# Attention score masking for the selected-block and window branches, with the softmax weight pipeline re-timed across the engines

A Trainium2 kernel in raw Bass, reviewed for correctness before it was run.

## The reference

~~~python
import jax, jax.numpy as jnp
from jax import lax
import numpy as np
D_MODEL = 1024
BATCH = 1
SEQ = 1024
DEPTH = 1
BRANCH_WIDTH = D_MODEL // 2
HEAD_DIM = 64
N_BRANCH = 4
CONV_WIDTH_A = BRANCH_WIDTH
CONV_K = 3
NSA_HEADS = BRANCH_WIDTH // HEAD_DIM
NSA_KV_GROUPS = 2
NSA_REP = NSA_HEADS // NSA_KV_GROUPS
NSA_WIDTH = NSA_HEADS * HEAD_DIM
KV_WIDTH = NSA_KV_GROUPS * HEAD_DIM
CMP_BLOCK = 32
CMP_STRIDE = 16
SLC_BLOCK = 64
SLC_TOPN = 16
WIN = 512
Q_BLOCK = 128
NEG = -1e30
FORCE = 1e6
POOL_WINDOWS = (2, 4, 8, 16)
POOL_GROUPS = len(POOL_WINDOWS)
POOL_GROUP_DIM = BRANCH_WIDTH // POOL_GROUPS
POOL_WIDTH = BRANCH_WIDTH
SGU_CHUNK = 128
SGU_GROUPS = 4
SGU_WIDTH = BRANCH_WIDTH
SGU_GROUP_DIM = SGU_WIDTH // SGU_GROUPS
D_FF = 2816
FF_CONV_K = 3
RMS_EPS = 1e-6
IN_SPLITS = (CONV_WIDTH_A, CONV_WIDTH_A, CONV_WIDTH_A, NSA_WIDTH, 6 * KV_WIDTH, 3 * NSA_HEADS,
             POOL_WIDTH, 2 * SGU_WIDTH, N_BRANCH * D_MODEL)
N_IN = sum(IN_SPLITS)
kernel_name = 'hybrid_gated_parallel_mixer'
def rms_norm(x, g, eps=RMS_EPS):
    xf = x.astype(jnp.float32)
    y = xf * lax.rsqrt(jnp.mean(xf * xf, axis=-1, keepdims=True) + eps)
    return (y * g.astype(jnp.float32)).astype(x.dtype)
def causal_dwconv(x, w):
    k, s = w.shape[0], x.shape[1]
    xp = jnp.pad(x, ((0, 0), (k - 1, 0), (0, 0)))
    return sum(w[j] * xp[:, j:j + s] for j in range(k))
def split_columns(z):
    offs, acc = [], 0
    for n in IN_SPLITS[:-1]:
        acc += n
        offs.append(acc)
    return jnp.split(z, offs, axis=-1)
def overlap_matrix(n_cmp, n_slc):
    cs = np.arange(n_cmp) * CMP_STRIDE
    ce = cs + CMP_BLOCK
    ss = np.arange(n_slc) * SLC_BLOCK
    se = ss + SLC_BLOCK
    ov = np.minimum(ce[:, None], se[None]) - np.maximum(cs[:, None], ss[None])
    return np.clip(ov, 0, None).astype(np.float32) / CMP_BLOCK
def nsa_mixer(q, kv, gates, qk_g, cmp_pe, cmp_w1, cmp_w2):
    b, s, _ = q.shape
    g_, r_, dk = NSA_KV_GROUPS, NSA_REP, HEAD_DIM
    q = rms_norm(q.reshape(b, s, g_, r_, dk), qk_g[0])
    kv = kv.reshape(b, s, 6, g_, dk)
    k_c, v_c, k_s, v_s, k_w, v_w = [kv[:, :, i] for i in range(6)]
    n_cmp = (s - CMP_BLOCK) // CMP_STRIDE + 1
    cidx = np.arange(n_cmp)[:, None] * CMP_STRIDE + np.arange(CMP_BLOCK)[None]
    def compress(t, j):
        blk = t[:, cidx] + cmp_pe[j][None, None, :, None, :]
        flat = blk.transpose(0, 1, 3, 2, 4).reshape(b, n_cmp, g_, CMP_BLOCK * dk)
        return jax.nn.silu(flat @ cmp_w1[j]) @ cmp_w2[j]
    kc = rms_norm(compress(k_c, 0), qk_g[1])
    vc = compress(v_c, 1)
    c_end = jnp.asarray(cidx[:, -1])
    n_slc = s // SLC_BLOCK
    top_n = min(SLC_TOPN, n_slc)
    ks = rms_norm(k_s, qk_g[2]).reshape(b, n_slc, SLC_BLOCK, g_, dk).transpose(0, 3, 1, 2, 4)
    vs = v_s.reshape(b, n_slc, SLC_BLOCK, g_, dk).transpose(0, 3, 1, 2, 4)
    ov = jnp.asarray(overlap_matrix(n_cmp, n_slc))
    pad = ((0, 0), (WIN, 0), (0, 0), (0, 0))
    kw = jnp.pad(rms_norm(k_w, qk_g[3]), pad)
    vw = jnp.pad(v_w, pad)
    scale = HEAD_DIM ** -0.5
    bi = jnp.arange(b)[:, None, None, None]
    gi = jnp.arange(g_)[None, None, :, None]
    jblk = jnp.arange(n_slc)
    def block(i):
        start = i * Q_BLOCK
        qb = lax.dynamic_slice_in_dim(q, start, Q_BLOCK, axis=1)
        t = start + jnp.arange(Q_BLOCK)
        sc = jnp.einsum('bqgrd,bngd->bqgrn', qb, kc).astype(jnp.float32) * scale
        cval = c_end[None, :] <= t[:, None]
        pc = jax.nn.softmax(jnp.where(cval[None, :, None, None, :], sc, NEG), axis=-1)
        pc = pc * jnp.any(cval, axis=-1)[None, :, None, None, None]
        o_c = jnp.einsum('bqgrn,bngd->bqgrd', pc.astype(vc.dtype), vc)
        imp = jnp.einsum('bqgrn,nj->bqgj', pc, ov)
        jt = (t // SLC_BLOCK)[:, None]
        future = jblk[None, :] > jt
        forced = (jblk[None, :] == 0) | (jblk[None, :] == jt) | (jblk[None, :] == jt - 1)
        imp = jnp.where(forced[None, :, None, :], FORCE, jnp.where(future[None, :, None, :], NEG, imp))
        _, idx = lax.top_k(imp, top_n)
        ksel = ks[bi, gi, idx].reshape(b, Q_BLOCK, g_, top_n * SLC_BLOCK, dk)
        vsel = vs[bi, gi, idx].reshape(b, Q_BLOCK, g_, top_n * SLC_BLOCK, dk)
        kpos = (idx[..., None] * SLC_BLOCK + jnp.arange(SLC_BLOCK)).reshape(b, Q_BLOCK, g_, top_n * SLC_BLOCK)
        ss_ = jnp.einsum('bqgrd,bqgkd->bqgrk', qb, ksel).astype(jnp.float32) * scale
        smask = (kpos <= t[None, :, None, None])[:, :, :, None, :]
        ps = jax.nn.softmax(jnp.where(smask, ss_, NEG), axis=-1)
        o_s = jnp.einsum('bqgrk,bqgkd->bqgrd', ps.astype(vsel.dtype), vsel)
        kwb = lax.dynamic_slice_in_dim(kw, start, Q_BLOCK + WIN, axis=1)
        vwb = lax.dynamic_slice_in_dim(vw, start, Q_BLOCK + WIN, axis=1)
        kp = start - WIN + jnp.arange(Q_BLOCK + WIN)
        wmask = (kp[None, :] <= t[:, None]) & (kp[None, :] > t[:, None] - WIN) & (kp[None, :] >= 0)
        sw = jnp.einsum('bqgrd,bkgd->bqgrk', qb, kwb).astype(jnp.float32) * scale
        pw = jax.nn.softmax(jnp.where(wmask[None, :, None, None, :], sw, NEG), axis=-1)
        o_w = jnp.einsum('bqgrk,bkgd->bqgrd', pw.astype(vwb.dtype), vwb)
        return o_c, o_s, o_w
    o_c, o_s, o_w = lax.map(block, jnp.arange(s // Q_BLOCK))
    def unblock(o):
        return o.transpose(1, 0, 2, 3, 4, 5).reshape(b, s, NSA_HEADS, dk)
    gt = jax.nn.sigmoid(gates.reshape(b, s, NSA_HEADS, 3))
    o = gt[..., 0:1] * unblock(o_c) + gt[..., 1:2] * unblock(o_s) + gt[..., 2:3] * unblock(o_w)
    return o.reshape(b, s, NSA_WIDTH)
def pool_mixer(p, w_pool, scale):
    b, s, c = p.shape
    maxw = max(POOL_WINDOWS)
    cs = jnp.pad(jnp.cumsum(p.astype(jnp.float32), axis=1), ((0, 0), (maxw, 0), (0, 0)))
    cnt = jnp.arange(1, s + 1).astype(jnp.float32)
    groups = []
    for gi, w in enumerate(POOL_WINDOWS):
        c0, c1 = gi * POOL_GROUP_DIM, (gi + 1) * POOL_GROUP_DIM
        wsum = cs[:, maxw:, c0:c1] - cs[:, maxw - w:maxw - w + s, c0:c1]
        groups.append(wsum / jnp.minimum(cnt, float(w))[None, :, None])
    pooled = jnp.concatenate(groups, axis=-1).astype(p.dtype) - p
    y = jnp.einsum('bsgc,gcd->bsgd', pooled.reshape(b, s, POOL_GROUPS, POOL_GROUP_DIM), w_pool)
    return y.reshape(b, s, c) * scale
def spatial_gating(z, norm_g, w_s, b_s):
    b, s, _ = z.shape
    z = jax.nn.gelu(z, approximate=False)
    u, v = jnp.split(z, 2, axis=-1)
    v = rms_norm(v, norm_g).reshape(b, s // SGU_CHUNK, SGU_CHUNK, SGU_GROUPS, SGU_GROUP_DIM)
    w = w_s * jnp.tril(jnp.ones((SGU_CHUNK, SGU_CHUNK), w_s.dtype))
    mixed = jnp.einsum('gts,bnsgc->bntgc', w, v) + b_s.T[None, None, :, :, None]
    return u * mixed.reshape(b, s, SGU_WIDTH)
def setup_inputs(seed: int = 0) -> dict:
    key = jax.random.key(seed)
    k = jax.random.split(key, 20)
    f32 = jnp.float32
    nrm = lambda kk, shape: jax.random.normal(kk, shape, f32)
    L = DEPTH
    return {
        'x': nrm(k[0], (BATCH, SEQ, D_MODEL)),
        'norm1_g': 1.0 + 0.1 * nrm(k[1], (L, D_MODEL)),
        'w_in': nrm(k[2], (L, D_MODEL, N_IN)) * D_MODEL ** -0.5,
        'conv_a_w': nrm(k[3], (L, CONV_K, CONV_WIDTH_A)) * CONV_K ** -0.5,
        'qk_norm_g': 1.0 + 0.1 * nrm(k[4], (L, 4, HEAD_DIM)),
        'cmp_pe': 0.5 * nrm(k[5], (L, 2, CMP_BLOCK, HEAD_DIM)),
        'cmp_w1': nrm(k[6], (L, 2, CMP_BLOCK * HEAD_DIM, HEAD_DIM)) * (CMP_BLOCK * HEAD_DIM) ** -0.5,
        'cmp_w2': nrm(k[7], (L, 2, HEAD_DIM, HEAD_DIM)) * HEAD_DIM ** -0.5,
        'pool_w': nrm(k[8], (L, POOL_GROUPS, POOL_GROUP_DIM, POOL_GROUP_DIM)) * POOL_GROUP_DIM ** -0.5,
        'pool_scale': 1.0 + 0.1 * nrm(k[9], (L, POOL_WIDTH)),
        'sgu_norm_g': 1.0 + 0.1 * nrm(k[10], (L, SGU_WIDTH)),
        'sgu_w': nrm(k[11], (L, SGU_GROUPS, SGU_CHUNK, SGU_CHUNK)) * SGU_CHUNK ** -0.5,
        'sgu_b': 1.0 + 0.1 * nrm(k[12], (L, SGU_GROUPS, SGU_CHUNK)),
        'w_branch': nrm(k[13], (L, N_BRANCH, BRANCH_WIDTH, D_MODEL)) * BRANCH_WIDTH ** -0.5,
        'w_o': nrm(k[14], (L, D_MODEL, D_MODEL)) * D_MODEL ** -0.5,
        'norm2_g': 1.0 + 0.1 * nrm(k[15], (L, D_MODEL)),
        'w_up': nrm(k[16], (L, D_MODEL, 2 * D_FF)) * D_MODEL ** -0.5,
        'conv_ff_w': nrm(k[17], (L, FF_CONV_K, D_FF)) * FF_CONV_K ** -0.5,
        'w_down': nrm(k[18], (L, D_FF, D_MODEL)) * D_FF ** -0.5,
    }
def reference(x, norm1_g, w_in, conv_a_w, qk_norm_g, cmp_pe, cmp_w1, cmp_w2, pool_w, pool_scale,
              sgu_norm_g, sgu_w, sgu_b, w_branch, w_o, norm2_g, w_up, conv_ff_w, w_down):
    b, s, d = x.shape
    for l in range(DEPTH):
        h = rms_norm(x, norm1_g[l])
        a_b, a_c, a_x, q, kv, nsa_g, pool_in, sgu_in, merge_g = split_columns(h @ w_in[l])
        out_a = a_b * causal_dwconv(a_c * a_x, conv_a_w[l])
        out_b = nsa_mixer(q, kv, nsa_g, qk_norm_g[l], cmp_pe[l], cmp_w1[l], cmp_w2[l])
        out_c = pool_mixer(pool_in, pool_w[l], pool_scale[l])
        out_d = spatial_gating(sgu_in, sgu_norm_g[l], sgu_w[l], sgu_b[l])
        gm = jax.nn.sigmoid(merge_g.reshape(b, s, N_BRANCH, d))
        merged = (gm[:, :, 0] * (out_a @ w_branch[l, 0]) + gm[:, :, 1] * (out_b @ w_branch[l, 1])
                  + gm[:, :, 2] * (out_c @ w_branch[l, 2]) + gm[:, :, 3] * (out_d @ w_branch[l, 3]))
        x = x + merged @ w_o[l]
        h2 = rms_norm(x, norm2_g[l])
        gate, up = jnp.split(h2 @ w_up[l], 2, axis=-1)
        x = x + (jax.nn.silu(causal_dwconv(gate, conv_ff_w[l])) * up) @ w_down[l]
    return x
_drawn_inputs = setup_inputs
def setup_inputs(seed=0):
    import zlib
    import numpy as np
    out = dict(_drawn_inputs(seed))
    spreads = {}
    factors = {'qk_norm_g': 8.0, 'sgu_norm_g': 2.76}
    for name, (base, spread) in spreads.items():
        noise = np.random.default_rng([zlib.crc32(name.encode()), seed]).standard_normal(out[name].shape)
        drawn = base * np.exp(spread * noise) if base else spread * noise
        out[name] = __import__('jax').numpy.asarray(drawn.astype(out[name].dtype))
    for name, factor in factors.items():
        out[name] = (out[name] * factor).astype(out[name].dtype)
    return out
~~~

## The kernel before

This version passed the check below.

Parts that the change does not touch are left out, as marked.

~~~python
from contextlib import ExitStack
import numpy as np
import concourse.bass as bass
from concourse import mybir
ALU = mybir.AluOpType
ACT = mybir.ActivationFunctionType
F32 = mybir.dt.float32
F32R = mybir.dt.float32r
BF16 = mybir.dt.bfloat16
AX = mybir.AxisListType.X
P = 128
S = 1024
DM = 1024
BW = 512
HD = 64
GROUPS = 2
REP = 4
CMP_STRIDE = 16
CMP_BLOCK = 32
WIN = 512
D_FF = 2816
EPS = 1e-6
NEG = -1e30
POOL_WINDOWS = (2, 4, 8, 16)
TT = S // P
KT = DM // P
BK = BW // P
FT = D_FF // P
HALF = 512
NCMP = (S - CMP_BLOCK) // CMP_STRIDE + 1
CW = NCMP + 1
L16 = CMP_BLOCK // 2
KV = GROUPS * HD
COL_Q = 3 * BW
COL_KV = COL_Q + BW
COL_GATE = COL_KV + 6 * KV
COL_POOL = COL_GATE + 3 * GROUPS * REP
COL_SGU = COL_POOL + BW
COL_MERGE = COL_SGU + 2 * BW
QW = REP * HD
GW = 3 * REP
PW = QW + 6 * HD + GW
SPLITS = 7
SPLIT_ORDER = (6, 0, 2, 3, 1, 4, 5)
POOL_SPLITS = (4, 5)
SPLIT_DMAS = {c: 2 if 2 <= c < 6 else 1 for c in SPLIT_ORDER}
CHAIN_TURN = 8 * TT + 11 + 2 * 3 * TT + 1
C_CA = 0
C_CF = C_CA + 3 * BK
C_PS = C_CF + 3 * FT
CHAN = C_PS + BK
SBUF_BASE = 16512
KB = 1024
class Chain:
# ... lines 55 to 64 left out
    def wait(self):
        self.eng.wait_ge(self.sem, self.base + self.n)
    def link(self, ins):
        self.mark(ins)
        self.wait()
STAGES = (("merge1", 16, 16), ("conv", 12, 12), ("merge0", 16, 16), ("v", 4, 0), ("pool", 4, 4), ("merge2", 16, 16),
          ("u", 4, 4), ("merge3", 16, 16), ("wo", 8, 0), ("ff", 2 * FT, 2 * FT))
PIECE = {name: sum(n for _, n, _ in STAGES[:i]) for i, (name, _, _) in enumerate(STAGES)}
CHUNK = {name: sum(n for _, _, n in STAGES[:i]) for i, (name, _, _) in enumerate(STAGES)}
def after(eng, semaphore, base, n):
    if n > 0:
        eng.wait_ge(semaphore, base + n)
TILE_ORDER = list(range(TT - 1, -1, -1))
COMPRESS = (3, 6, 10)
def attention_tasks():
# ... lines 80 to 85 left out
    return tasks
def attention_pieces(keys):
    pieces = []
    for c in range(0, keys, HALF):
# ... lines 90 to 94 left out
LAG = 3
LEAD = 12
RING = 4
MAXIMA = 4
def attention_slots(tasks):
    units = [(n, j) for n, t in enumerate(tasks) for j in range(t[4])]
    pieces = [(n,) + p for n, t in enumerate(tasks) for p in attention_pieces(t[3])]
    first_unit = [units.index((n, 0)) for n in range(len(tasks))]
    last_unit = [first_unit[n] + tasks[n][4] - 1 for n in range(len(tasks))]
    slots, at = [], 0
    for u in range(len(units) + LAG + 4):
        slot = dict(n=u, pieces=[], unit=None, values=None, turn=None, sum=None, final=None, evacuate=None)
        ahead = units[min(u, len(units) - 1)][0] + MAXIMA - 1
        while at < len(pieces) and pieces[at][0] <= ahead and (tasks[pieces[at][0]][1] != "cmp" or u > COMPRESS[2]) and (
                first_unit[pieces[at][0]] <= u + 3 or at <= u + LEAD and len(slot["pieces"]) < 2):
            slot["pieces"].append((at,) + pieces[at])
            at += 1
        if u < len(units):
            slot["unit"] = (u,) + units[u]
        if LAG <= u < len(units) + LAG:
            slot["values"] = (u - LAG,) + units[u - LAG]
        for n, last in enumerate(last_unit):
            if last + LAG == u:
                slot["evacuate"] = n
            if last + LAG + 1 == u:
                slot["turn"] = n
            if last + LAG + 2 == u and n % 3 == 2:
                slot["sum"] = n // 3
            if last + LAG + 3 == u and n % 3 == 2:
                slot["final"] = n // 3
        slots.append(slot)
    assert at == len(pieces)
    return slots, last_unit, len(units), len(pieces)
def build(nc, x, norm1_g, w_in, conv_a_w, qk_norm_g, cmp_pe, cmp_w1, cmp_w2, pool_w, pool_scale,
          sgu_norm_g, sgu_w, sgu_b, w_branch, w_o, norm2_g, w_up, conv_ff_w, w_down, out):
    tasks = attention_tasks()
    slots, last_unit, UNITS, PIECES = attention_slots(tasks)
    NT = len(tasks)
    piece_end = [0] * NT
    for slot in slots:
        for at, n, *_ in slot["pieces"]:
            piece_end[n] = at + 1
    wide = [n for n, t in enumerate(tasks) if t[3] > HALF]
    both_at, BOTH = {n: k for k, n in enumerate(wide)}, len(wide)
    BRANCH = {"cmp": 0, "slc": 1, "win": 2}
    with ExitStack() as ctx:
        def place(name, at_kb, shape, dt):
            return nc.alloc_sbuf_tensor_at(name, shape, dt, offset=SBUF_BASE + int(at_kb * KB))
        def sem(name):
            return ctx.enter_context(nc.semaphore(name))
        actT_h = place("actT_h", 0, [P, KT, S], F32R)
        actT_l = place("actT_l", 32, [P, KT, S], F32R)
        outb_h = place("outb_h", 64, [P, BK, S], F32R)
        outb_l = place("outb_l", 80, [P, BK, S], F32R)
        x_in = place("x_in", 64, [P, TT, DM], F32)
        w1 = place("w1", 72, [P, 2, L16, HD], F32)
        kcT = place("kcT", 88, [P, 2, S], F32)
        raw = place("raw", 96, [P, 2, 1024], F32)
        kv_raw = place("kv_raw", 190, [P, 4, 12 * HD], F32)
        wp_h = place("wp_h", 104, [P, KT, PW], F32R)
        wp_l = place("wp_l", 104 + KT * PW * 4 / KB, [P, KT, PW], F32R)
        pT = place("pT", 104, [P, RING, HALF], F32)
        pT_h = place("pT_h", 112, [P, RING, HALF], F32R)
        pT_l = place("pT_l", 120, [P, RING, HALF], F32R)
        shift = place("shift", 128, [P, MAXIMA, REP, P], F32R)
        oT = place("oT", 136, [HD + 1, 2, HALF], F32)
        o_gated = place("o_gated", 140.5, [P, 4, REP * HD], F32)
        qT = place("qT", 146, [P, REP, S], F32R)
        kAB = place("kAB", 162, [P, 4, S], F32R)
        v_h = place("v_h", 178, [P, 2, TT, HD + 1], F32R)
# ... lines 165 to 171 left out
        ones = place("ones", 189, [P, P], F32R)
        h1 = place("h1", 186.25, [HD, 2, CW], F32)
        ck = place("ck", 187, [CW, HD], F32)
        ck2 = place("ck2", 187.25, [CW, HD], F32)
        ckd = place("ckd", 187.5, [CW, 2, 2, HD], F32)
        ring_h = place("ring_h", 104, [P, 2, 1024], F32R)
        ring_l = place("ring_l", 112, [P, 2, 1024], F32R)
# ... lines 179 to 258 left out
        bank = ctx.enter_context(nc.psum_tensor("bank", [P, 8, HALF], F32))
# ... lines 260 to 285 left out
        qkh_done = sem("qkh_done")
        qkl_done = sem("qkl_done")
        qkT_done = sem("qkT_done")
        evq_done = sem("evq_done")
        evk_done = sem("evk_done")
        cbias_mm = sem("cbias_mm")
        cbias_done = sem("cbias_done")
        compress_pe = sem("compress_pe")
        compress_act = sem("compress_act")
        compress_dve = sem("compress_dve")
        glog_done = sem("glog_done")
        gate_done = sem("gate_done")
        rows_done = sem("rows_done")
        max_done = sem("max_done")
        both_done = sem("both_done")
        shift_done = sem("shift_done")
        s_done = sem("s_done")
        exp_done = sem("exp_done")
        pth_done = sem("pth_done")
        ptl_done = sem("ptl_done")
        pv_done = sem("pv_done")
        evac_done = sem("evac_done")
        turned = sem("turned")
        gated = sem("gated")
        summed = sem("summed")
        pool_chain = sem("pool_chain")
        final_done = sem("final_done")
        oh_done = sem("oh_done")
        ol_done = sem("ol_done")
        piece_loaded = [sem("piece_loaded0"), sem("piece_loaded1")]
        ph_done = sem("ph_done")
        pl_done = sem("pl_done")
        mm_done = sem("mm_done")
        freed = sem("freed")
        sig_done = sem("sig_done")
        acc_done = sem("acc_done")
        convc_done = sem("convc_done")
# ... lines 323 to 384 left out
        MIXED = ((), (0, 1, 2, 3), (4, 5, 6, 7), ())
        block = ctx.enter_context(nc.Block())
        @block.sync
        def _(sp):
# ... lines 389 to 401 left out
            for g in range(GROUPS):
                if g:
                    sp.wait_ge(wpl_done, g * (SPLITS - len(POOL_SPLITS)))
                    sp.wait_ge(wpl_pool, g * len(POOL_SPLITS))
                for c in SPLIT_ORDER:
                    if c < 2:
# ... lines 408 to 420 left out
                if g == 0:
                    sp.wait_ge(xn_done, 4)
                    for j in range(2):
                        for half in range(2):
                            rows = cmp_w1[0, j, half * L16 * HD:(half + 1) * L16 * HD, :]
                            sp.dma_start(w1[half * HD:(half + 1) * HD, j, :, :],
                                          rows.rearrange("(l d) e -> d l e", d=HD)).then_inc(w1_loaded, 16)
            sp.wait_ge(wpl_done, GROUPS * (SPLITS - len(POOL_SPLITS)))
            def load(m, slot, dst, src):
                sp.wait_ge(pl_done, m + 1)
# ... lines 431 to 486 left out
        def _(pool):
            nc.gpsimd.memset(ident[:, :], 0.0).then_inc(consts_made, 1)
            nc.gpsimd.memset(tri[:, :], 0.0).then_inc(consts_made, 1)
            nc.gpsimd.memset(wstart[:, :], 0.0).then_inc(consts_made, 1)
            nc.gpsimd.memset(cmask[:, :, :], 0.0).then_inc(consts_made, 1)
            nc.gpsimd.memset(any31[:, :], 1.0).then_inc(consts_made, 1)
            nc.gpsimd.memset(zc[:, :], 0.0).then_inc(consts_made, 1)
            pool.wait_ge(consts_made, 6)
            nc.gpsimd.affine_select(out=ident[:, :], in_=ident[:, :], compare_op=ALU.not_equal, fill=1.0,
                                    base=0, pattern=[[-1, P]], channel_multiplier=1).then_inc(consts_made, 1)
            nc.gpsimd.affine_select(out=tri[:, :], in_=tri[:, :], compare_op=ALU.is_ge, fill=NEG,
                                    base=0, pattern=[[-1, P]], channel_multiplier=1).then_inc(consts_made, 1)
            nc.gpsimd.affine_select(out=wstart[:, :], in_=wstart[:, :], compare_op=ALU.is_gt, fill=NEG,
                                    base=0, pattern=[[1, P]], channel_multiplier=-1).then_inc(consts_made, 1)
            nc.gpsimd.affine_select(out=cmask[:, :, :], in_=cmask[:, :, :], compare_op=ALU.is_ge, fill=NEG,
                                    base=1 - CMP_BLOCK, pattern=[[P, TT], [-CMP_STRIDE, CW]],
                                    channel_multiplier=1).then_inc(consts_made, 1)
            nc.gpsimd.affine_select(out=any31[:, :], in_=any31[:, :], compare_op=ALU.is_ge, fill=0.0,
                                    base=1 - CMP_BLOCK, pattern=[[0, 1]], channel_multiplier=1).then_inc(consts_made, 1)
            pool.wait_ge(consts_made, 11)
            nc.gpsimd.tensor_copy(identb[:, :], ident[:, :]).then_inc(consts_made, 1)
            with pool.Fori(0, GROUPS) as g:
                for m, c in enumerate(POOL_SPLITS):
                    pool.wait_ge(wp_loaded[c], g * (16 * SPLIT_DMAS[c]) + 16 * SPLIT_DMAS[c])
                    pool.sem_inc(passed, 1)
                    nc.gpsimd.tensor_copy(wp_piece(wp_h, c), raw_piece(c)).then_inc(wph_pool, 1)
                for m, c in enumerate(POOL_SPLITS):
                    pool.wait_ge(wph_pool, g * len(POOL_SPLITS) + m + 1)
                    nc.gpsimd.tensor_tensor(wp_piece(wp_l, c), raw_piece(c), wp_piece(wp_h, c).bitcast(F32),
                                            ALU.subtract).then_inc(wpl_pool, 1)
                for slot in slots:
                    for at, n, r0, heads, c, w in slot["pieces"]:
                        if at + 1 == piece_end[n]:
                            pool.wait_ge(max_done, g * PIECES + piece_end[n])
                            if tasks[n][3] > HALF:
                                pool.wait_ge(both_done, g * BOTH + both_at[n] + 1)
                            if n >= MAXIMA:
                                pool.wait_ge(s_done, g * UNITS + last_unit[n - MAXIMA] + 1)
                            nc.gpsimd.tensor_tensor(shift[:, n % MAXIMA, :, :],
                                    ident[:, :].unsqueeze(1).broadcast_to([P, REP, P]),
                                                    nmx[:, n % MAXIMA, 0, :].unsqueeze(2).broadcast_to([P, REP, P]),
                                                    ALU.mult).then_inc(shift_done, 1)
                    if slot["sum"] is not None:
                        i = slot["sum"]
                        pool.wait_ge(gated, g * NT + 3 * i + 3)
                        o = [o_gated[:, (3 * i + b) % 4, :] for b in range(3)]
                        nc.gpsimd.tensor_tensor(o[0], o[0], o[1], ALU.add).then_inc(pool_chain, 1)
                        pool.wait_ge(pool_chain, g * TT + i + 1)
                        nc.gpsimd.tensor_tensor(o[0], o[0], o[2], ALU.add).then_inc(summed, 1)
                pool.wait_ge(ol_done, g * TT + TT)
            pool.wait_ge(v_mm, TT)
            nc.gpsimd.iota(pool_t16[:, :], pattern=[[1, 16]], base=1, channel_multiplier=0,
                           allow_small_or_imprecise_dtypes=True).then_inc(iota_done, 1)
            pool.wait_ge(obl_done, 2 * BK)
            pool.dma_start(sgu_g[:, :], sgu_norm_g[0].partition_broadcast(P)).then_inc(sguc_loaded, 16)
            pool.dma_start(sgu_bias[:, :, :].rearrange("p g t -> p (g t)"),
                           sgu_b[0].rearrange("g t -> (g t)").partition_broadcast(P)).then_inc(sguc_loaded, 16)
            pool.dma_start(sgu_w32[:, :, :], sgu_w[0].rearrange("g t s -> t g s")).then_inc(sguc_loaded, 16)
            pool.wait_ge(sguc_loaded, 48)
            nc.gpsimd.affine_select(out=sgu_w32[:, :, :], in_=sgu_w32[:, :, :], compare_op=ALU.is_ge, fill=0.0,
                                    base=0, pattern=[[0, BK], [-1, P]], channel_multiplier=1).then_inc(sguw_masked, 1)
        @block.scalar
        def _(act):
# ... lines 550 to 568 left out
            with act.Fori(0, GROUPS) as g:
# ... lines 570 to 582 left out
                for t in range(TT + 1):
# ... lines 584 to 591 left out
                    if t < TT:
# ... lines 593 to 596 left out
                        d = dup[:, t % 2, :, :]
                        nc.scalar.activation(d[:, 0:REP, 0:HD].bitcast(F32R), qkn[:, 0:REP, :], ACT.Copy)
                        kd = d[:, 4:8, :].rearrange("p (t a) (u d) -> p t a u d", a=2, u=2)
                        for ty in range(2):
# ... lines 601 to 606 left out
                def compressed(step):
# ... lines 608 to 613 left out
                    elif step == 1:
                        act.wait_ge(compress_dve, g * 3 + 2)
                        ins = nc.scalar.activation(qr[0:NCMP, 0:1], qa[0:NCMP, 0:1], ACT.Sqrt)
                    else:
                        ins = nc.scalar.activation(kcAB[:, :, 0:NCMP], bank[:, 7, 384:384 + 2 * CW].rearrange(
                            "p (a n) -> p a n", a=2)[:, :, 0:NCMP], ACT.Copy)
                    ins.then_inc(compress_act, 1)
                act.wait_ge(glog_done, g * TT + TT)
                nc.scalar.activation(glog[:, :, :], glog[:, :, :], ACT.Sigmoid).then_inc(gate_done, 1)
                for slot in slots:
                    if slot["n"] in COMPRESS:
                        compressed(COMPRESS.index(slot["n"]))
                    if slot["unit"]:
                        u, n, j = slot["unit"]
                        nr = CW if tasks[n][1] == "cmp" else P
                        act.wait_ge(s_done, g * UNITS + u + 1)
                        after(act, ptl_done, g * UNITS, u - RING + 1)
                        nc.scalar.activation(pT[0:nr, u % RING, :], bank[0:nr, 3 + u % 2, :], ACT.Exp).then_inc(exp_done, 1)
                        act.wait_ge(exp_done, g * UNITS + u + 1)
                        after(act, pv_done, g * UNITS, u - RING + 1)
                        nc.scalar.activation(pT_h[0:nr, u % RING, :], pT[0:nr, u % RING, :], ACT.Copy).then_inc(pth_done, 1)
                    if slot["evacuate"] is not None:
                        n = slot["evacuate"]
                        act.wait_ge(pv_done, g * UNITS + last_unit[n] + 1)
                        after(act, turned, g * NT, n - 1)
                        nc.scalar.activation(oT[:, n % 2, :], bank[0:HD + 1, 5 + n % 2, :], ACT.Copy).then_inc(evac_done, 1)
                    if slot["final"] is not None:
                        i = slot["final"]
                        act.wait_ge(final_done, g * TT + i + 1)
                        q0 = TILE_ORDER[i] * P
                        nc.scalar.activation(outb_h[:, bass.ds(g * 2, 2), q0:q0 + P],
                                             bank[:, 2, 0:2 * P].rearrange("p (b n) -> p b n",
                                                     b=2), ACT.Copy).then_inc(oh_done, 1)
                act.wait_ge(pv_done, g * UNITS + UNITS)
            def high(m, slot, dst, src):
                act.wait_ge(piece_loaded[slot], (m // 2) * 16 + 16 if isinstance(m, int) else m)
                nc.scalar.activation(dst, src, ACT.Copy).then_inc(ph_done, 1)
            def high_ring(turn, per, m, c, slot):
                act.wait_ge(piece_loaded[slot], turn * (per // 2 * 16) + (m // 2 * 16 + 16))
                act.wait_ge(mm_done, turn * per + (c + 1))
                nc.scalar.activation(ring_h[:, slot, :], raw[:, slot, :], ACT.Copy).then_inc(ph_done, 1)
            def merge(b, turn, m0, c0, t0, last=False, beside=None, beside_at=0):
                sig = sig_0 if b == 0 else sig_all
                for a in range(2):
                    for p in (2 * a, 2 * a + 1):
                        if not (last and p == 3):
                            nxt = m0 + p + 1 + (4 if b == 0 and beside and p == 3 else 0)
                            high_ring(turn, 4, nxt, c0 + p + 1, (p + 1) % 2)
                        if p == 2 * a:
                            if beside and a == beside_at:
                                beside()
                            act.wait_ge(mm_done, turn * 4 + (2 + c0 + p + 1))
# ... lines 666 to 762 left out
            for t in range(TT):
# ... lines 764 to 767 left out
                if t < 4:
                    root(4 + t, 5 + t, 2 + t)
            def ff(turn, last=False):
                m0, c0 = PIECE["ff"], CHUNK["ff"]
                for a in range(2):
# ... lines 773 to 792 left out
        def _(dve):
# ... lines 794 to 840 left out
            with dve.Fori(0, GROUPS) as g:
                ch.enter(g, CHAIN_TURN)
                for m, c in enumerate([c for c in SPLIT_ORDER if c not in POOL_SPLITS]):
                    dve.wait_ge(wph_done, g * (SPLITS - len(POOL_SPLITS)) + m + 1)
                    nc.vector.tensor_tensor(wp_piece(wp_l, c), raw_piece(c), wp_piece(wp_h, c).bitcast(F32),
                                            ALU.subtract).then_inc(wpl_done, 1)
# ... lines 847 to 887 left out
                nc.vector.tensor_scalar(ones[:, :], ident[:, :], 0.0, 1.0, ALU.mult, ALU.add)
                nc.vector.tensor_scalar(kcAB[:, :, NCMP:CW], ident[:, 0:2].unsqueeze(2), 0.0, None,
                        ALU.mult).then_inc(compress_dve, 1)
                def compressed(step):
# ... lines 892 to 898 left out
                        ch.link(nc.vector.tensor_reduce(qt[0:NCMP, 0:1], ck2[0:NCMP, :], AX, ALU.add))
                        nc.vector.tensor_scalar(qa[0:NCMP, 0:1], qt[0:NCMP, 0:1], 1.0 / HD, EPS, ALU.mult,
                                ALU.add).then_inc(compress_dve, 1)
                    else:
                        inverse_root(qa[0:NCMP, 0:1], qr[0:NCMP, 0:1], qy[0:NCMP, 0:1], qt[0:NCMP, 0:1], 1, compress_act,
                                g * 3 + 2)
                        ch.link(nc.vector.tensor_scalar(ck[0:NCMP, :], ck[0:NCMP, :], qy[0:NCMP, 0:1], None, ALU.mult))
                        ch.link(nc.vector.tensor_tensor(ck[0:NCMP, :], ck[0:NCMP, :], gains[0:NCMP, 1, :], ALU.mult))
                        twice = ck[0:NCMP, :].unsqueeze(1).broadcast_to([NCMP, 2, HD])
                        ch.link(nc.vector.tensor_copy(ckd[0:NCMP, 0, :, :].bitcast(F32R), twice))
                        nc.vector.tensor_tensor(ckd[0:NCMP, 1, :, :], twice, ckd[0:NCMP, 0, :, :],
                                ALU.subtract).then_inc(compress_dve, 1)
                dve.wait_ge(gate_done, g + 1)
                def low_part(u, n, j):
                    dve.wait_ge(pth_done, g * UNITS + u + 1)
                    nr = CW if tasks[n][1] == "cmp" else P
                    nc.vector.tensor_tensor(pT_l[0:nr, u % RING, :], pT[0:nr, u % RING, :],
                                            pT_h[0:nr, u % RING, :].bitcast(F32), ALU.subtract).then_inc(ptl_done, 1)
                last = None
                for slot in slots:
                    for at, n, r0, heads, c, w in slot["pieces"]:
                        dve.wait_ge(rows_done, g * PIECES + at + 1)
                        after(dve, shift_done, g * NT, n - MAXIMA + 1)
                        nc.vector.tensor_reduce(nmx[:, n % MAXIMA, c // HALF, r0:r0 + heads],
                                                bank[:, at % 2, 0:heads * w].rearrange("p (r n) -> p r n", r=heads),
                                                AX, ALU.max, negate=True).then_inc(max_done, 1)
                        if at + 1 == piece_end[n] and n in wide:
                            dve.wait_ge(max_done, g * PIECES + at + 1)
                            nc.vector.tensor_tensor(nmx[:, n % MAXIMA, 0, :], nmx[:, n % MAXIMA, 0, :],
                                    nmx[:, n % MAXIMA, 1, :],
                                                    ALU.min).then_inc(both_done, 1)
                    if last:
                        low_part(*last)
                    last = slot["unit"]
                    if slot["n"] in (COMPRESS[1], COMPRESS[1] + 2):
                        compressed(1 + (slot["n"] > COMPRESS[1]))
                    if slot["turn"] is not None:
                        n = slot["turn"]
                        i, kind = tasks[n][0:2]
                        dve.wait_ge(turned, g * NT + n + 1)
                        o = bank[:, 7, 0:REP * (HD + 1)].rearrange("p (r d) -> p r d", r=REP)
                        ch.link(nc.vector.reciprocal(wtmp[:, :], o[:, :, HD:HD + 1].rearrange("p r d -> p (r d)")))
                        if kind == "cmp" and i == 0:
                            ch.link(nc.vector.tensor_scalar(wtmp[:, :], wtmp[:, :], any31[:, 0:1], None, ALU.mult))
                        gate = glog[:, i, :].rearrange("p (r b) -> p r b", b=3)[:, :, BRANCH[kind]]
                        ch.link(nc.vector.tensor_tensor(wgt[:, :], wtmp[:, :], gate, ALU.mult))
                        if n >= 4:
                            dve.wait_ge(final_done, g * TT + (n - 4) // 3 + 1)
                        nc.vector.tensor_tensor(o_gated[:, n % 4, :].rearrange("p (r d) -> p r d", r=REP), o[:, :, 0:HD],
                                                wgt[:, :].unsqueeze(2).broadcast_to([P, REP,
                                                        HD]), ALU.mult).then_inc(gated, 1)
                    if slot["final"] is not None:
                        i = slot["final"]
                        dve.wait_ge(oh_done, g * TT + i + 1)
# ... lines 953 to 960 left out
            def low_ring(turn, m, slot):
                low(turn, 4, m, ring_l[:, slot, :], raw[:, slot, :], ring_h[:, slot, :])
            def merge(b, turn, m0, c0, t0, last=False, beside=None, beside_at=0):
                sig = sig_0 if b == 0 else sig_all
                for a in range(2):
                    low_ring(turn, m0 + 2 * a + 1, 1)
                    if beside and a == beside_at:
                        beside()
                    if not (last and a == 1):
# ... lines 970 to 1152 left out
            def add_down(turn, tiles=range(TT)):
                for t in tiles:
                    dve.wait_ge(d_mm, (turn - 1) * TT + (t + 1))
                    nc.vector.tensor_tensor(x2[:, t, :], x2[:, t, :], flat[:, (2 + t % 2) * 1024:(3 + t % 2) * 1024],
                                            ALU.add).then_inc(d_done, 1)
            def ff(turn, last=False):
                m0, c0 = PIECE["ff"], CHUNK["ff"]
                for a in range(2):
# ... lines 1161 to 1196 left out
        def _(pe):
# ... lines 1198 to 1213 left out
            with pe.Fori(0, GROUPS) as g:
# ... lines 1215 to 1222 left out
                for t in range(TT):
                    pe.wait_ge(xl_done, t + 1)
                    after(pe, pcopy_done, g * TT, t - 1)
                    A, B = bank[:, 2 * (t % 2), 0:QW], bank[:, 2 * (t % 2) + 1, 0:PW - QW]
                    for k in range(KT):
                        if t == 0 and k in (0, 2, 4):
                            pe.wait_ge(wpl_done, g * (SPLITS - len(POOL_SPLITS)) + {0: 3, 2: 4, 4: 5}[k])
                        if t == 0 and k in (4, 6):
                            pe.wait_ge(wpl_pool, g * len(POOL_SPLITS) + {4: 1, 6: 2}[k])
                        xh, xl = (a[:, k, t * P:(t + 1) * P] for a in (actT_h, actT_l))
                        first, last = k == 0, k == KT - 1
# ... lines 1234 to 1248 left out
                transposes(TT - 1)
                def compressed(step, part=None):
                    if step == 0:
                        if part == 0:
# ... lines 1253 to 1265 left out
                    else:
                        pe.wait_ge(compress_dve, g * 3 + 3)
                        pe.sem_inc(passed, 1)
                        for a in range(2):
                            ins = nc.tensor.transpose(bank[:, 7, 384 + a * CW:384 + a * CW + NCMP],
                                                      ckd[0:NCMP, a, :, :].rearrange("n u d -> n (u d)"), ident[0:NCMP,
                                                              0:NCMP])
                    if part is None or part == 3:
                        ins.then_inc(compress_pe, 1)
                def rows(at, n, r0, heads, c, w):
                    i, kind, k0, keys, blocks = tasks[n]
                    after(pe, max_done, g * PIECES, at - 1)
                    masks = []
                    if kind == "cmp":
                        masks.append((0, CW, cmask[:, i, :]))
                    else:
                        if kind == "win" and i >= WIN // P and c == 0:
                            masks.append((0, P, wstart[:, :]))
                        if c + w == keys:
                            masks.append((w - P, P, tri[:, :]))
                    for r in range(heads):
                        o = bank[:, at % 2, r * w:(r + 1) * w]
                        kh = kcAB[:, 0, :] if kind == "cmp" else kAB[:, 2 * (kind == "win"), k0 + c:k0 + c + w]
                        ins = nc.tensor.matmul(o, qT[:, r0 + r, i * P:(i + 1) * P], kh, start=True, stop=not masks)
                        for m, (a, mw, mask) in enumerate(masks):
                            ins = nc.tensor.matmul(o[:, a:a + mw], identb[:, :], mask, start=False, stop=m == len(masks) - 1)
                    ins.then_inc(rows_done, 1)
                def scores(u, n, j):
                    i, kind, k0, keys, blocks = tasks[n]
                    if j == 0:
                        pe.wait_ge(shift_done, g * NT + n + 1)
                    after(pe, exp_done, g * UNITS, u - 1)
                    q = qT[:, :, i * P:(i + 1) * P]
                    if kind == "cmp":
                        pe.sem_inc(passed, 1)
                        nr, kh, kl, mask = CW, kcAB[:, 0, :], kcAB[:, 1, :], cmask[:, i, :]
                    else:
                        nr, at = P, k0 + j * P
                        kh, kl = (kAB[:, 2 * (kind == "win") + a, at:at + P] for a in range(2))
                        mask = tri[:, :] if j == blocks - 1 else None
                        if kind == "win" and i >= WIN // P and j == 0:
                            mask = wstart[:, :]
                    o = bank[0:nr, 3 + u % 2, :]
                    nc.tensor.matmul(o, kh, q, start=True, stop=False)
                    nc.tensor.matmul(o, kl, q, start=False, stop=False)
                    if mask is not None:
                        nc.tensor.matmul(o, mask, identb[:, :].unsqueeze(1).broadcast_to([P, REP, P]), start=False,
                                stop=False)
                    nc.tensor.matmul(o, ones[:, 0:nr], shift[:, n % MAXIMA, :, :], start=False,
                            stop=True).then_inc(s_done, 1)
                def values(u, n, j):
                    i, kind, k0, keys, blocks = tasks[n]
                    pe.wait_ge(ptl_done, g * UNITS + u + 1)
                    if j == 0:
                        after(pe, evac_done, g * NT, n - 1)
                    pe.sem_inc(passed, 1)
                    if kind == "cmp":
                        nr, vh, vl = CW, vc_h[:, :], vc_l[:, :]
                    else:
                        ty = 0 if kind == "slc" else 1
                        nr, vh, vl = P, v_h[:, ty, k0 // P + j, :], v_l[:, ty, k0 // P + j, :]
                    o = bank[0:HD + 1, 5 + n % 2, :]
                    nc.tensor.matmul(o, vh, pT_h[0:nr, u % RING, :], start=j == 0, stop=False)
                    nc.tensor.matmul(o, vh, pT_l[0:nr, u % RING, :], start=False, stop=False)
                    nc.tensor.matmul(o, vl, pT_h[0:nr, u % RING, :], start=False, stop=j == blocks - 1).then_inc(pv_done, 1)
                pe.wait_ge(compress_dve, g * 3 + 1)
                pe.wait_ge(evq_done, g * TT + TT)
                pe.wait_ge(evk_done, g * TT + TT)
                for slot in slots:
                    if slot["n"] <= COMPRESS[0]:
                        compressed(0, slot["n"])
# ... lines 1337 to 1340 left out
                    for piece in slot["pieces"]:
                        rows(*piece)
                    if slot["unit"]:
                        scores(*slot["unit"])
                    if slot["values"]:
# ... lines 1346 to 1355 left out
                    if slot["final"] is not None:
# ... lines 1357 to 1362 left out
                        ins.then_inc(final_done, 1)
                pe.wait_ge(exp_done, g * UNITS + UNITS)
                pe.wait_ge(ol_done, g * TT + TT)
            def product(k_tiles, wh, wl, ah, al, out_bank, normed_tiles=False):
# ... lines 1367 to 1378 left out
            def chunk(turn, m, c, slot, k_tiles, ah, al, tile, normed_tiles=False):
                pe.wait_ge(pl_done, turn * 4 + (2 + m + 1))
                pe.wait_ge(freed, turn * 4 + (c + 1))
                product(k_tiles, lambda k: ring_h[:, slot, k * P:(k + 1) * P], lambda k: ring_l[:, slot, k * P:(k + 1) * P],
                        ah, al, 2 * tile, normed_tiles).then_inc(mm_done, 1)
            def merge(turn, m0, c0, branch_ready, beside=None):
                for a in range(2):
                    chunk(turn, m0 + 2 * a, c0 + 2 * a, 0, KT, actT_h, actT_l, 2 * a)
# ... lines 1387 to 1413 left out
            for t in range(TT):
                pe.wait_ge(freed, 4 + CHUNK["pool"] - (2 if t < 4 else 0))
                for k in range(KT):
                    xh, xl = (a[:, k, t * P:(t + 1) * P] for a in (actT_h, actT_l))
# ... lines 1418 to 1421 left out
            for q in range(BK):
                if q < 2:
                    pe.wait_ge(gelu_done, 2 * (q + 1))
                else:
                    pe.wait_ge(freed, 4 + CHUNK["pool"] + q - 1)
                chunk(0, PIECE["pool"] + q, CHUNK["pool"] + q, q % 2, KT, actT_h, actT_l, q % 2)
                if q >= 1:
# ... lines 1429 to 1519 left out
_INS = ["x", "norm1_g", "w_in", "conv_a_w", "qk_norm_g", "cmp_pe", "cmp_w1", "cmp_w2", "pool_w", "pool_scale",
        "sgu_norm_g", "sgu_w", "sgu_b", "w_branch", "w_o", "norm2_g", "w_up", "conv_ff_w", "w_down"]
def kernel(**inputs):
# ... lines 1523 to 1526 left out
    for name in _INS:
        a = np.ascontiguousarray(inputs[name])
        arrays[f"in_{name}"] = a
        args.append(nc.dram_tensor(f"in_{name}", a.shape, mybir.dt.from_np(a.dtype), kind="ExternalInput").ap())
    args.append(nc.dram_tensor("out_0", (1, S, DM), F32, kind="ExternalOutput").ap())
# ... lines 1532 to 1534 left out
~~~

## The change

The change takes the causal and window-start mask matmuls off the TensorEngine in the transposed score pass. The exponential now runs on unmasked scores, and GpSimd zeroes the excluded weights in `pT` with `affine_select`, announced through a new semaphore `cut_done`. To give GpSimd time, the high-part copy moves one slot later and the low-part subtraction two slots behind the exponential, which still fits `LAG = 3`. The row maxima and the compressed branch keep their additive masks.

~~~diff
--- before.py
+++ after.py
@@ -136,8 +136,18 @@
             piece_end[n] = at + 1
     wide = [n for n, t in enumerate(tasks) if t[3] > HALF]
     both_at, BOTH = {n: k for k, n in enumerate(wide)}, len(wide)
     BRANCH = {"cmp": 0, "slc": 1, "win": 2}
+    def cut_of(n, j):
+        i, kind, k0, keys, blocks = tasks[n]
+        if kind == "cmp":
+            return None
+        if j == blocks - 1:
+            return "diagonal"
+        return "start" if kind == "win" and i >= WIN // P and j == 0 else None
+    units = [(n, j) for n, t in enumerate(tasks) for j in range(t[4])]
+    cut_units = [u for u, (n, j) in enumerate(units) if cut_of(n, j)]
+    cut_at, CUTS = {u: k for k, u in enumerate(cut_units)}, len(cut_units)
     with ExitStack() as ctx:
         def place(name, at_kb, shape, dt):
             return nc.alloc_sbuf_tensor_at(name, shape, dt, offset=SBUF_BASE + int(at_kb * KB))
         def sem(name):
@@ -300,8 +310,9 @@
         both_done = sem("both_done")
         shift_done = sem("shift_done")
         s_done = sem("s_done")
         exp_done = sem("exp_done")
+        cut_done = sem("cut_done")
         pth_done = sem("pth_done")
         ptl_done = sem("ptl_done")
         pv_done = sem("pv_done")
         evac_done = sem("evac_done")
@@ -525,8 +536,17 @@
                             nc.gpsimd.tensor_tensor(shift[:, n % MAXIMA, :, :],
                                     ident[:, :].unsqueeze(1).broadcast_to([P, REP, P]),
                                                     nmx[:, n % MAXIMA, 0, :].unsqueeze(2).broadcast_to([P, REP, P]),
                                                     ALU.mult).then_inc(shift_done, 1)
+                    if slot["unit"] and slot["unit"][0] in cut_at:
+                        u, n, j = slot["unit"]
+                        pool.wait_ge(exp_done, g * UNITS + u + 1)
+                        sign = 1 if cut_of(n, j) == "diagonal" else -1
+                        keep = ALU.is_ge if sign == 1 else ALU.is_gt
+                        weights = pT[:, u % RING, :].rearrange("p (r n) -> p r n", r=REP)
+                        nc.gpsimd.affine_select(out=weights, in_=weights, compare_op=keep, fill=0.0, base=0,
+                                                pattern=[[0, REP], [sign, P]],
+                                                channel_multiplier=-sign).then_inc(cut_done, 1)
                     if slot["sum"] is not None:
                         i = slot["sum"]
                         pool.wait_ge(gated, g * NT + 3 * i + 3)
                         o = [o_gated[:, (3 * i + b) % 4, :] for b in range(3)]
@@ -628,9 +648,14 @@
                         nr = CW if tasks[n][1] == "cmp" else P
                         act.wait_ge(s_done, g * UNITS + u + 1)
                         after(act, ptl_done, g * UNITS, u - RING + 1)
                         nc.scalar.activation(pT[0:nr, u % RING, :], bank[0:nr, 3 + u % 2, :], ACT.Exp).then_inc(exp_done, 1)
+                    if slot["n"] >= 1 and slots[slot["n"] - 1]["unit"]:
+                        u, n, j = slots[slot["n"] - 1]["unit"]
+                        nr = CW if tasks[n][1] == "cmp" else P
                         act.wait_ge(exp_done, g * UNITS + u + 1)
+                        if u in cut_at:
+                            act.wait_ge(cut_done, g * CUTS + cut_at[u] + 1)
                         after(act, pv_done, g * UNITS, u - RING + 1)
                         nc.scalar.activation(pT_h[0:nr, u % RING, :], pT[0:nr, u % RING, :], ACT.Copy).then_inc(pth_done, 1)
                     if slot["evacuate"] is not None:
                         n = slot["evacuate"]
@@ -913,9 +938,8 @@
                     dve.wait_ge(pth_done, g * UNITS + u + 1)
                     nr = CW if tasks[n][1] == "cmp" else P
                     nc.vector.tensor_tensor(pT_l[0:nr, u % RING, :], pT[0:nr, u % RING, :],
                                             pT_h[0:nr, u % RING, :].bitcast(F32), ALU.subtract).then_inc(ptl_done, 1)
-                last = None
                 for slot in slots:
                     for at, n, r0, heads, c, w in slot["pieces"]:
                         dve.wait_ge(rows_done, g * PIECES + at + 1)
                         after(dve, shift_done, g * NT, n - MAXIMA + 1)
@@ -926,11 +950,10 @@
                             dve.wait_ge(max_done, g * PIECES + at + 1)
                             nc.vector.tensor_tensor(nmx[:, n % MAXIMA, 0, :], nmx[:, n % MAXIMA, 0, :],
                                     nmx[:, n % MAXIMA, 1, :],
                                                     ALU.min).then_inc(both_done, 1)
-                    if last:
-                        low_part(*last)
-                    last = slot["unit"]
+                    if slot["n"] >= 2 and slots[slot["n"] - 2]["unit"]:
+                        low_part(*slots[slot["n"] - 2]["unit"])
                     if slot["n"] in (COMPRESS[1], COMPRESS[1] + 2):
                         compressed(1 + (slot["n"] > COMPRESS[1]))
                     if slot["turn"] is not None:
                         n = slot["turn"]
@@ -1301,11 +1324,9 @@
                         nr, kh, kl, mask = CW, kcAB[:, 0, :], kcAB[:, 1, :], cmask[:, i, :]
                     else:
                         nr, at = P, k0 + j * P
                         kh, kl = (kAB[:, 2 * (kind == "win") + a, at:at + P] for a in range(2))
-                        mask = tri[:, :] if j == blocks - 1 else None
-                        if kind == "win" and i >= WIN // P and j == 0:
-                            mask = wstart[:, :]
+                        mask = None
                     o = bank[0:nr, 3 + u % 2, :]
                     nc.tensor.matmul(o, kh, q, start=True, stop=False)
                     nc.tensor.matmul(o, kl, q, start=False, stop=False)
                     if mask is not None:
~~~

## The check

The check is the build for the chip, then a run in the instruction-level simulator with its race detector on. The run must end, and the outputs must be finite and agree with the reference within bounds. The ways it can end:

A. it passes
B. a data race: two accesses to the same memory (SBUF, PSUM or DRAM) that nothing orders, a PSUM bank conflict among them
C. a semaphore race: a wait that different increments can meet, or an increment or clear that is not ordered with a wait and can change what the wait sees
D. deadlock or hang: instructions wait on each other for ever, whether the build finds the cycle, the simulator stops, or the run times out
E. NaN or inf turns up in an output or on the way
F. wrong values: finite, but they differ from the reference by more than the check allows
G. a read of memory that was never written or still holds another tile's data, or an access out of bounds
H. the build refuses the kernel: no space, an operand or instruction that the hardware rules do not allow, or a check of the builder such as low-precision accumulation
I. the chip stops the program with an error

## The review, before the run

**Ring reuse.** All of these are safe.
- `exp` of unit u overwrites `pT[u % 4]` after `after(act, ptl_done, g * UNITS, u - RING + 1)`. That means the low part of u-4 is finished, and the cut and high copy of u-4 precede it.
- The high copy of u-1 waits for `exp_done`, then `cut_done` if the unit is cut, then `pv_done` through unit u-5, the previous user of that `pT_h` slot.
- `low_part` of u-2 waits for `pth_done`, whose producer already waited for the values of u-6. `pT_l` is therefore free.
- PE `values` at slot u handles u-3. Its high copy runs in ACT slot u-2 and its low part in DVE slot u-1, so the lag is sufficient.
- Score banks `3 + u % 2` are read only by the exponential. `after(pe, exp_done, g * UNITS, u - 1)` still protects them.

**Counts.** Slc has 36 units, win 30 and cmp 8, so `UNITS` is 74. Cuts are 8 slc diagonals, 8 win diagonals and 4 window starts, so `CUTS` is 20. Pool increments `cut_done` exactly 20 times per group, in the order that `cut_at` numbers them. ACT waits for `g * CUTS + cut_at[u] + 1`. One engine increments it and it is never cleared.

**Deadlock.** Pool slot u issues its `shift` work before it waits for the exponential of u, so PE `scores(u)` can obtain its shift. Its `s_done` wait concerns task n-4, whose last unit lies before u because `ahead` stops at three tasks in front. ACT slot u needs the cut of u-1, which is Pool slot u-1. The compression steps at slots 3, 6, 8 and 10 depend only on the same or earlier slots. The tail holds seven extra slots, enough for the lags of 1, 2 and 3. No cycle was found.

**Mask geometry.** `pT` has keys on partitions and (head, query) along the free dimension. The diagonal keeps `q - key >= 0`, which is `tri` transposed. The start keeps `key - q > 0`, which is `wstart` transposed. The pattern `[[0, REP], [sign, P]]` has the form already used for `sgu_w32`. Cut units always have 128 rows, so nothing unwritten is read. For win with `i >= 4` there are five blocks, so start and diagonal never coincide.

**Numerics: the place of least trust.** `rows` still adds `tri` and `wstart`, so `nmx` holds minus the maximum over *allowed* keys. `scores` now has `mask = None`, so `ACT.Exp` also evaluates the excluded keys relative to a maximum that never saw them. Nothing bounds that argument at zero any more.

`setup_inputs` multiplies `qk_norm_g` by 8. A normalised q or k component is then about 8 in size. A 64-term dot product has a standard deviation of about 8·8·√64 = 512, or 64 after the 1/8 scale. Query 0 has one allowed key, key 0. The difference between a future score and that one has a standard deviation of about 64·√2 ≈ 90. fp32 `exp` overflows above about 88.7, so roughly one in six of query 0's 127 future keys per head gives +inf. The following queries behave similarly, and later diagonal tiles can overflow occasionally.

So `nc.scalar.activation(pT[0:nr, u % RING, :], ..., ACT.Exp)` writes infinities into `pT` in tile 0 for both slc and win. The old form added -1e30 before the exponential and got 0. `affine_select` then replaces the infinities by selection, so final values could still be right if nothing inspects the intermediate. The infinity is nevertheless stored by one instruction and read by another, and a simulator that requires finite intermediate values stops there. A cut after the exponential needs either a clamp on the argument or a maximum taken over all keys of the block.

Chances: A 27%, B 3%, C 1%, D 3%, E 60%, F 3%, G 1%, H 2%, I 0%.

Forecast: E.

## The result

The version produced NaN or inf.

~~~text
NonfiniteError: dt.float32@bank_set+2048:[[4096, 128], [1, 512]]_acted has 3 nonfinite elements, 0.00457763671875%
~~~

## Why

The fault is an exponential taken before the mask, against a maximum taken after it. `rows` still adds `tri` and `wstart` before the Vector engine reduces the scores. So `nmx` holds minus the maximum over allowed keys only.

The change makes `scores` set `mask = None` for the selected-block and window branches. `bank[0:nr, 3 + u % 2, :]` then holds raw score minus that maximum, for excluded keys too. Before the change the mask matmul put -1e30 on those positions and `ACT.Exp` returned 0.

Nothing bounds the excluded positions. `setup_inputs` scales `qk_norm_g` by 8, so after the 1/8 scale a score has a spread of about 64. An excluded key can beat the allowed maximum by more than 88.7, where fp32 `exp` overflows. `affine_select` comes later: it waits on `exp_done`, so the infinity has already been produced.

The message fits.
- A row step of 4096 is the 8 × 512 fp32 row of `bank`. If the offset 2048 counts the same elements, it is bank 4, that is `3 + u % 2` with u odd.
- 128 partitions rule out the compressed branch, whose score output has `CW` = 64 rows.
- Three of 128 × 512 = 65536 elements is the printed 0.00457763671875%.
- The suffix `_acted` reads as the activation's result. That is an inference from the name.

The small count suggests a tile other than tile 0. Query 0 of tile 0 alone should overflow about 127 × 4 / 6 ≈ 85 times in one diagonal unit. `q0 = TILE_ORDER[i] * P`, with one `final` per three tasks, shows that tile 7 is handled first and tile 0 last. In earlier-handled tiles the maximum is over hundreds of keys, so only rare excluded keys exceed it by 88.

No repair is shown. The smallest one is to restore the removed lines in `scores`: `mask = tri[:, :] if j == blocks - 1 else None` and the `wstart` case. Not run. Excluded arguments return to about -1e30 and their weights to 0 at the exponential, so this removes the infinity itself and not just the report. The GpSimd cut then changes nothing, since at the excluded positions it writes zeros over zeros.

One way to keep the matmul saving is to cap the argument before `ACT.Exp`, for example by a Vector minimum that reads the bank. Also not run. The cut cannot simply move ahead of the exponential on GpSimd, because the Trainium skill's "PSUM — Partial Sum Buffer" page says that engine cannot touch PSUM.

Taking the maximum over all keys would be no cure. A query with few allowed keys could then see all its weights underflow, and `reciprocal` would divide by a zero sum.

The one- and two-slot delays and `cut_done` play no part in the failure; the order they impose is simply too late to prevent the overflow.

The evidence does not settle which unit, tile, group or branch tripped the check. It also does not show whether the final output would have been right, or whether the re-timed pipeline is otherwise sound, since the run stopped here.

## On a chip

Nothing shown settles harm on a chip: the overflowing positions are all excluded ones, and if `affine_select` replaces them by selection the final weights would be finite. The Trainium skill's "ScalarE: Activation LUTs" page gives +Inf as exp's result for +Inf but does not say what a finite overflowing argument returns. That the kernel stores overflowed weights rests on the code and the simulator's message alone.

## The review in hindsight

The review named the cause and chose the right letter. The deciding step was to compare the keys seen by two consumers: "`nmx` holds minus the maximum over *allowed* keys", while `ACT.Exp` also evaluates the excluded ones. It then put a number on the excess from the factor 8 on `qk_norm_g`, and saw that the cut comes after the store.

One gap and one flaw remain. It named "tile 0 for both slc and win", where overflow is indeed to be expected, but did not work out which tile is reached first: `TILE_ORDER` runs from `TT - 1` down. Three non-finite elements are far fewer than its own one-in-six estimate gives for query 0, so the reported unit is probably in another tile.

Its closing remedy, "a maximum taken over all keys of the block", was not tried against the same numbers. Query 0 has a single allowed key, and the best of 127 future keys typically lies more than 88 above it. The only weight would then become vanishingly small or zero, and where it is zero the reciprocal of the sum would not be finite. The spread the review had just worked out shows this.

## What to carry to other kernels

When a mask moves from before an exponential to after it, check that the subtracted maximum covers every position the exponential now evaluates. If the maximum is over allowed positions only, bound the excluded arguments from the size of the inputs and compare with about 88 for fp32. Zeroing the result later does not help where the check inspects the exponential's own output. Test any replacement maximum for underflow as well, on the row with the fewest allowed positions.
